# Hand-over from routing to the first expert: split turn of the first gathered tile, and extra PE work in the routing tail

A Trainium2 kernel in raw Bass, reviewed for correctness before it was run.

## The reference

~~~python
import math
import jax, jax.numpy as jnp
from jax import lax
import numpy as np
D_MODEL = 1024
BATCH = 1
SEQ = 512
DEPTH = 1
DEC_BATCH = 1
DEC_SEQ = 32
PAST_LEN = 128
CHUNK = 64
SSM_WIDTH = D_MODEL // 2
SSM_GROUP = 16
SSM_GROUPS = SSM_WIDTH // SSM_GROUP
SSM_STATE = 64
DT_MIN = 1e-3
DT_MAX = 1e-1
POOL_WIDTH = D_MODEL // 2
POOL_WINDOWS = (2, 4, 8, 16)
POOL_GROUPS = len(POOL_WINDOWS)
POOL_GROUP_IN = POOL_WIDTH // POOL_GROUPS
POOL_GROUP_OUT = D_MODEL // POOL_GROUPS
POOL_HIST = max(POOL_WINDOWS) - 1
N_BRANCHES = 2
IN_WIDTH = SSM_WIDTH + POOL_WIDTH + N_BRANCHES * D_MODEL
N_EXPERT_GROUPS = 4
EXPERTS_PER_GROUP = 8
N_EXPERTS = N_EXPERT_GROUPS * EXPERTS_PER_GROUP
TOP_K_INNER = 2
D_EXPERT = D_MODEL // 2
EPS = 1e-6
kernel_name = 'hybrid_s5_pool_hmoe_stream_step'
def _rmsnorm(x, g):
    xf = x.astype(jnp.float32)
    r = lax.rsqrt(jnp.mean(xf * xf, axis=-1, keepdims=True) + EPS)
    return (xf * r * g.astype(jnp.float32)).astype(x.dtype)
def _ssm_discretise(a_re, a_im, log_dt, b_re, b_im):
    lam_re = jnp.minimum(a_re.astype(jnp.float32), -1e-4)
    lam_im = a_im.astype(jnp.float32)
    dt = jnp.exp(log_dt.astype(jnp.float32))[:, None]
    mag = jnp.exp(lam_re * dt)
    ang = lam_im * dt
    abar_re = mag * jnp.cos(ang)
    abar_im = mag * jnp.sin(ang)
    num_re = abar_re - 1.0
    num_im = abar_im
    den = lam_re * lam_re + lam_im * lam_im
    k_re = (num_re * lam_re + num_im * lam_im) / den
    k_im = (num_im * lam_re - num_re * lam_im) / den
    br = b_re.astype(jnp.float32)
    bi = b_im.astype(jnp.float32)
    bbar_re = k_re[..., None] * br - k_im[..., None] * bi
    bbar_im = k_re[..., None] * bi + k_im[..., None] * br
    return abar_re, abar_im, bbar_re, bbar_im
def _scan_combine(e1, e2):
    a1r, a1i, b1r, b1i = e1
    a2r, a2i, b2r, b2i = e2
    ar = a2r * a1r - a2i * a1i
    ai = a2r * a1i + a2i * a1r
    br = a2r * b1r - a2i * b1i + b2r
    bi = a2r * b1i + a2i * b1r + b2i
    return ar, ai, br, bi
def _ssm_branch(u, h0_re, h0_im, abar_re, abar_im, bbar_re, bbar_im, c_re, c_im, d, w_glu_a, w_glu_b):
    b, l, _ = u.shape
    uf = u.astype(jnp.float32).reshape(b, l, SSM_GROUPS, SSM_GROUP)
    bu_re = jnp.einsum('blgp,gnp->blgn', uf, bbar_re)
    bu_im = jnp.einsum('blgp,gnp->blgn', uf, bbar_im)
    h0r = h0_re.astype(jnp.float32)
    h0i = h0_im.astype(jnp.float32)
    bu_re = bu_re.at[:, 0].add(abar_re * h0r - abar_im * h0i)
    bu_im = bu_im.at[:, 0].add(abar_re * h0i + abar_im * h0r)
    a_re = jnp.broadcast_to(abar_re, bu_re.shape)
    a_im = jnp.broadcast_to(abar_im, bu_im.shape)
    _, _, h_re, h_im = lax.associative_scan(_scan_combine, (a_re, a_im, bu_re, bu_im), axis=1)
    y = (jnp.einsum('blgn,gpn->blgp', h_re, c_re.astype(jnp.float32))
         - jnp.einsum('blgn,gpn->blgp', h_im, c_im.astype(jnp.float32))
         + d.astype(jnp.float32) * uf)
    g = jax.nn.gelu(y.reshape(b, l, SSM_WIDTH)).astype(u.dtype)
    out = (g @ w_glu_a) * jax.nn.sigmoid(g @ w_glu_b)
    return out, h_re[:, -1], h_im[:, -1]
def _pool_branch(u, hist, start, pool_w, pool_scale):
    b, l, _ = u.shape
    uf = u.astype(jnp.float32)
    xp = jnp.concatenate([hist.astype(jnp.float32), uf], axis=1)
    cs = jnp.cumsum(xp, axis=1)
    cs0 = jnp.concatenate([jnp.zeros((b, 1, POOL_WIDTH), jnp.float32), cs], axis=1)
    pos = start + jnp.arange(l)
    pooled = []
    for gi, w in enumerate(POOL_WINDOWS):
        c0, c1 = gi * POOL_GROUP_IN, (gi + 1) * POOL_GROUP_IN
        hi = cs0[:, POOL_HIST + 1:, c0:c1]
        lo = cs0[:, POOL_HIST + 1 - w:POOL_HIST + 1 - w + l, c0:c1]
        cnt = jnp.minimum(w, pos + 1).astype(jnp.float32)[None, :, None]
        pooled.append((hi - lo) / cnt)
    pooled = jnp.stack(pooled, axis=2)
    z = (pooled - uf.reshape(b, l, POOL_GROUPS, POOL_GROUP_IN)).astype(u.dtype)
    o = jnp.einsum('blgc,gcd->blgd', z, pool_w).reshape(b, l, D_MODEL) * pool_scale
    return o, xp[:, -POOL_HIST:].astype(u.dtype)
def _hmoe(x, g, w_router_group, w_router_expert, w_gate, w_up, w_down):
    b, l, dm = x.shape
    xn = _rmsnorm(x, g).reshape(b * l, dm)
    n = b * l
    lg = (xn @ w_router_group).astype(jnp.float32)
    pg = jax.nn.softmax(lg, axis=-1)
    grp = jnp.argmax(lg, axis=-1)
    wg = jnp.max(pg, axis=-1)
    le = jnp.einsum('nd,dge->nge', xn, w_router_expert).astype(jnp.float32)
    le_sel = le[jnp.arange(n), grp]
    top_v, top_i = lax.top_k(le_sel, TOP_K_INNER)
    wk = jax.nn.softmax(top_v, axis=-1) * wg[:, None]
    eidx = grp[:, None] * EXPERTS_PER_GROUP + top_i
    combine = jnp.sum(jax.nn.one_hot(eidx, N_EXPERTS, dtype=jnp.float32) * wk[..., None], axis=1)
    y = jnp.zeros((n, dm), jnp.float32)
    for e in range(N_EXPERTS):
        h = jax.nn.silu(xn @ w_gate[e]) * (xn @ w_up[e])
        y = y + combine[:, e:e + 1] * (h @ w_down[e]).astype(jnp.float32)
    return x + y.reshape(b, l, dm).astype(x.dtype)
def setup_inputs(seed: int = 0) -> dict:
    key = jax.random.key(seed)
    ks = jax.random.split(key, 26)
    f32 = jnp.float32
    nrm = lambda k, s, sc: jax.random.normal(k, s, f32) * sc
    n_idx = jnp.arange(SSM_STATE, dtype=f32)
    return {
        'x_prompt': nrm(ks[0], (BATCH, SEQ, D_MODEL), 1.0),
        'x_sample': nrm(ks[1], (DEC_BATCH, DEC_SEQ, D_MODEL), 1.0),
        'state_ssm_re': nrm(ks[2], (DEPTH, DEC_BATCH, SSM_GROUPS, SSM_STATE), 0.1),
        'state_ssm_im': nrm(ks[3], (DEPTH, DEC_BATCH, SSM_GROUPS, SSM_STATE), 0.1),
        'cache_pool': nrm(ks[4], (DEPTH, DEC_BATCH, POOL_HIST, POOL_WIDTH), 1.0),
        'g_mix': 1.0 + nrm(ks[5], (DEPTH, D_MODEL), 0.02),
        'w_in': nrm(ks[6], (DEPTH, D_MODEL, IN_WIDTH), D_MODEL ** -0.5),
        'ssm_a_re': -0.5 + nrm(ks[7], (DEPTH, SSM_GROUPS, SSM_STATE), 0.01),
        'ssm_a_im': math.pi * n_idx + nrm(ks[8], (DEPTH, SSM_GROUPS, SSM_STATE), 0.01),
        'ssm_log_dt': jax.random.uniform(ks[9], (DEPTH, SSM_GROUPS), f32, math.log(DT_MIN), math.log(DT_MAX)),
        'ssm_b_re': nrm(ks[10], (DEPTH, SSM_GROUPS, SSM_STATE, SSM_GROUP), (2 * SSM_GROUP) ** -0.5),
        'ssm_b_im': nrm(ks[11], (DEPTH, SSM_GROUPS, SSM_STATE, SSM_GROUP), (2 * SSM_GROUP) ** -0.5),
        'ssm_c_re': nrm(ks[12], (DEPTH, SSM_GROUPS, SSM_GROUP, SSM_STATE), SSM_STATE ** -0.5),
        'ssm_c_im': nrm(ks[13], (DEPTH, SSM_GROUPS, SSM_GROUP, SSM_STATE), SSM_STATE ** -0.5),
        'ssm_d': nrm(ks[14], (DEPTH, SSM_GROUPS, SSM_GROUP), 1.0),
        'w_glu_a': nrm(ks[15], (DEPTH, SSM_WIDTH, D_MODEL), SSM_WIDTH ** -0.5),
        'w_glu_b': nrm(ks[16], (DEPTH, SSM_WIDTH, D_MODEL), SSM_WIDTH ** -0.5),
        'pool_w': nrm(ks[17], (DEPTH, POOL_GROUPS, POOL_GROUP_IN, POOL_GROUP_OUT), POOL_GROUP_IN ** -0.5),
        'pool_scale': 1.0 + nrm(ks[18], (DEPTH, D_MODEL), 0.02),
        'w_out': nrm(ks[19], (DEPTH, D_MODEL, D_MODEL), D_MODEL ** -0.5),
        'g_ffn': 1.0 + nrm(ks[20], (DEPTH, D_MODEL), 0.02),
        'w_router_group': nrm(ks[21], (DEPTH, D_MODEL, N_EXPERT_GROUPS), D_MODEL ** -0.5),
        'w_router_expert': nrm(ks[22], (DEPTH, D_MODEL, N_EXPERT_GROUPS, EXPERTS_PER_GROUP), D_MODEL ** -0.5),
        'w_exp_gate': nrm(ks[23], (DEPTH, N_EXPERTS, D_MODEL, D_EXPERT), D_MODEL ** -0.5),
        'w_exp_up': nrm(ks[24], (DEPTH, N_EXPERTS, D_MODEL, D_EXPERT), D_MODEL ** -0.5),
        'w_exp_down': nrm(ks[25], (DEPTH, N_EXPERTS, D_EXPERT, D_MODEL), D_EXPERT ** -0.5),
        'g_final': 1.0 + nrm(jax.random.fold_in(key, 99), (D_MODEL,), 0.02),
    }
def reference(x_prompt, x_sample, state_ssm_re, state_ssm_im, cache_pool, g_mix, w_in, ssm_a_re, ssm_a_im,
              ssm_log_dt, ssm_b_re, ssm_b_im, ssm_c_re, ssm_c_im, ssm_d, w_glu_a, w_glu_b, pool_w, pool_scale,
              w_out, g_ffn, w_router_group, w_router_expert, w_exp_gate, w_exp_up, w_exp_down, g_final):
    assert x_sample.shape[1] <= CHUNK
    disc = [_ssm_discretise(ssm_a_re[li], ssm_a_im[li], ssm_log_dt[li], ssm_b_re[li], ssm_b_im[li])
            for li in range(DEPTH)]
    def trunk(x, h_re, h_im, hist, start):
        new_re, new_im, new_hist = [], [], []
        for li in range(DEPTH):
            abar_re, abar_im, bbar_re, bbar_im = disc[li]
            xn = _rmsnorm(x, g_mix[li])
            proj = xn @ w_in[li]
            u_s = proj[..., :SSM_WIDTH]
            u_p = proj[..., SSM_WIDTH:SSM_WIDTH + POOL_WIDTH]
            gate_s = proj[..., SSM_WIDTH + POOL_WIDTH:SSM_WIDTH + POOL_WIDTH + D_MODEL]
            gate_p = proj[..., SSM_WIDTH + POOL_WIDTH + D_MODEL:]
            o_s, hr, hi = _ssm_branch(u_s, h_re[li], h_im[li], abar_re, abar_im, bbar_re, bbar_im,
                                      ssm_c_re[li], ssm_c_im[li], ssm_d[li], w_glu_a[li], w_glu_b[li])
            o_p, nh = _pool_branch(u_p, hist[li], start, pool_w[li], pool_scale[li])
            merged = jax.nn.sigmoid(gate_s) * o_s + jax.nn.sigmoid(gate_p) * o_p
            x = x + merged @ w_out[li]
            x = _hmoe(x, g_ffn[li], w_router_group[li], w_router_expert[li],
                      w_exp_gate[li], w_exp_up[li], w_exp_down[li])
            new_re.append(hr)
            new_im.append(hi)
            new_hist.append(nh)
        return _rmsnorm(x, g_final), jnp.stack(new_re), jnp.stack(new_im), jnp.stack(new_hist)
    bp = x_prompt.shape[0]
    zero_state = jnp.zeros((DEPTH, bp, SSM_GROUPS, SSM_STATE), jnp.float32)
    zero_hist = jnp.zeros((DEPTH, bp, POOL_HIST, POOL_WIDTH), x_prompt.dtype)
    y_prompt, re_p, im_p, hist_p = trunk(x_prompt, zero_state, zero_state, zero_hist, 0)
    y_sample, re_s, im_s, hist_s = trunk(x_sample, state_ssm_re, state_ssm_im, cache_pool, PAST_LEN)
    sd = state_ssm_re.dtype
    cd = cache_pool.dtype
    return (y_prompt, y_sample, re_p.astype(sd), im_p.astype(sd), hist_p.astype(cd),
            re_s.astype(sd), im_s.astype(sd), hist_s.astype(cd))
_drawn_inputs = setup_inputs
def setup_inputs(seed=0):
    import zlib
    import numpy as np
    out = dict(_drawn_inputs(seed))
    spreads = {}
    factors = {'ssm_a_re': 4.435,
     'ssm_c_re': 2.732,
     'pool_scale': 3.183,
     'g_ffn': 3.255,
     'g_final': 2.848}
    for name, (base, spread) in spreads.items():
        noise = np.random.default_rng([zlib.crc32(name.encode()), seed]).standard_normal(out[name].shape)
        drawn = base * np.exp(spread * noise) if base else spread * noise
        out[name] = __import__('jax').numpy.asarray(drawn.astype(out[name].dtype))
    for name, factor in factors.items():
        out[name] = (out[name] * factor).astype(out[name].dtype)
    return out
~~~

## The kernel before

This version passed the check below.

Parts that the change does not touch are left out, as marked.

~~~python
from contextlib import ExitStack
import concourse.bass as bass
from concourse import mybir
ALU = mybir.AluOpType
ACT = mybir.ActivationFunctionType
F32 = mybir.dt.float32
I32 = mybir.dt.int32
X = mybir.AxisListType.X
P = 128
D = 1024
SEQ, DEC = 512, 32
NT = SEQ + DEC
TT = 5
ROWS = [128, 128, 128, 128, 32]
OUT_ORDER = (4, 0, 1, 2, 3)
END_ORDER = (4, 0, 1, 2, 3)
KD = D // P
L = 8
NC = NT // L
PC = SEQ // L
G, N, Q = 32, 64, 16
NJ = G // 2
HIST = 15
WINDOWS = (2, 4, 8, 16)
NE, EG, EI = 32, 4, 8
F = 512
TILE = 64
EXTRA = (NT + TILE - 1) // TILE - 1
EPS = 1e-6
BIG = 3.0e38
NOV = NE * EXTRA * TILE
SKIP = 16384
HALF = NT // 2
SLOT = 4096
UPW = HIST + SEQ + HIST + DEC
SC = NC - PC
HW = NC + 1
O_W = 0
O_CPOW = 3 * SLOT
O_D = O_CPOW + 2 * NJ * 9 * Q
O_F = O_D + 8 * NT
O_XNT = O_F + SLOT
O_SGS = O_XNT + KD * NT
O_XTOK = O_SGS + 8 * NT
O_GB = O_XTOK + TT * D
O_MISC = O_GB + D
O_USQ = O_MISC + 1728
O_V = O_USQ + G * NC
O_UT = O_V + 4 * NT
O_Z = O_UT + 4 * UPW
O_GC = O_Z + 4 * NT
O_WR = O_GC + 2 * L * P
O_FIN = O_WR + 8 * 36
END = O_FIN + P
O_SGP = O_UC = O_XROW = O_D
O_JUNK0 = O_D + 2 * D
O_PROD = O_D + 2 * D
O_TOEP = O_ST = O_TEMP = O_F
O_MT = O_XNT
O_PARROWS = O_SGS
O_SNAT = O_RATE = O_XTOK
O_HSH = O_RATE + NJ * PC
O_RTMP = O_HSH + 2 * NJ * HW
O_COS, O_SIN = O_XTOK + 4 * D, O_XTOK + 5 * D
O_UPT = O_UT
O_POOLW = O_USQ
O_GT = O_V
O_WIN = O_D + 5 * NT
O_HISTROWS = O_USQ + D
O_X2T = O_GC
O_XG, O_XGT, O_GU = O_XTOK, O_XTOK + 2 * D, O_XTOK + 4 * D
O_SILU, O_H, O_YSB = O_GC, O_GC + 512, O_GC + D
RING = (0, SLOT, O_D, O_F, O_SGS, O_USQ, O_UT, 2 * SLOT, O_CPOW, O_XNT)
EARLY = 7
QUARTER = SLOT // 4
NS = len(RING)
NP = NE // 2
M_ID, M_PAR, M_HIST, M_PW, M_A4, M_TMP, M_SS, M_FIN, M_TRI, M_INV, M_MASK, M_EB = (
    0, 128, 228, 288, 576, 640, 1120, 1152, 1280, 1408, 1472, 1504)
M_ONES = 1600
TASKS = [(f"xt{i}", "act") for i in range(TT)] + [("par", "dve"), ("u0", "act"), ("ct", "dve")]
# ... lines 82 to 89 left out
NUM = {name: i for i, (name, _) in enumerate(TASKS)}
def emptied_by(owner, i):
    return sum(1 for _, o in TASKS[:i + 1] if o == owner)
def encoder_step(nc, a, out):
    ctx = ExitStack()
    with ctx:
        arena = ctx.enter_context(nc.sbuf_tensor("arena", [P, END], F32))
        ps = ctx.enter_context(nc.psum_tensor("ps", [P, 8, 512], F32))
        x2_rows = nc.dram_tensor("x2_rows", (NT, D), F32).ap()
        y_parts = nc.dram_tensor("y_parts", (4 * NT, F), F32).ap()
        ov_rows = nc.dram_tensor("ov_rows", (NOV, 4), F32).ap()
        kd = nc.dram_tensor("k_taps", (P, 512), F32).ap()
        def sem(name):
            return ctx.enter_context(nc.semaphore(name))
        def at(offset, words, rows=P, row0=0):
            return arena[row0:row0 + rows, offset:offset + words]
        def misc(offset, words, rows=P, row0=0):
            return at(O_MISC + offset, words, rows, row0)
        def slot(s):
# ... lines 109 to 285 left out
        def _(sp):
            def x_rows_in(i):
                return a["x_prompt"][0, i * P:(i + 1) * P] if i < 4 else a["x_sample"][0]
            for i in range(TT):
                sp.dma_start(x_tok[:ROWS[i], i, :], x_rows_in(i)).then_inc(x_in[i], 16)
            w_in = a["w_in"][0].rearrange("(k p) (b n) -> b p k n", p=P, b=6)
            glu = [a[n][0].rearrange("(k p) n -> p k n", p=P) for n in ("w_glu_a", "w_glu_b")]
# ... lines 293 to 322 left out
            for i in range(TT):
                sp.dma_start(x_tok[:ROWS[i], i, :], x_rows_in(i)).then_inc(x_again, 16)
            sp.dma_start(at(O_CPOW, SLOT).rearrange("p (k n) -> p k n", k=8), w_out[1]).then_inc(w_stream[3], 16)
            sp.wait_ge(emptied["act"], emptied_by("act", NUM["hist"]))
# ... lines 327 to 357 left out
            for q in range(4):
                part = slice(q * QUARTER, (q + 1) * QUARTER)
                for l in (gate_31, up_31):
                    sp.dma_start(ring[l % NS][:, part], experts[l % 3][NE - 1][:, part]).then_inc(last_in[q], 16)
            freed(down_31)
            for q in range(2):
                part = slice(2 * q * QUARTER, 2 * (q + 1) * QUARTER)
                sp.dma_start(ring[down_31 % NS][:, part], experts[2][NE - 1][:, part]).then_inc(last_in[4 + q], 16)
            sp.wait_ge(x2_stored, 16 * TT)
            sp.wait_ge(down_done, NE - 3)
# ... lines 368 to 379 left out
            for par in range(2):
                sp.wait_ge(y_stored[par], 16 * NP)
            for i in END_ORDER:
                src = y_parts[4 * i * P:4 * (i * P + ROWS[i])].rearrange("(t k) n -> t (k n)", k=4)
                sp.dma_start(y_end[i][:ROWS[i]], src).then_inc(y_back[i], 16)
            for n, i in enumerate(END_ORDER):
                sp.wait_ge(final_ready, n + 1)
                dst = out["y_prompt"][0, i * P:(i + 1) * P] if i < 4 else out["y_sample"][0]
                sp.dma_start(dst, x2_end[i][:ROWS[i]]).then_inc(outs_done, 16)
            sp.wait_ge(hist_out, 32)
            sp.wait_ge(outs_done, 16 * (4 + TT))
        @block.gpsimd
        def _(pool):
            done = [0]
            def step(ins):
                done[0] += 1
                ins.then_inc(step_pool, 1)
                pool.wait_ge(step_pool, done[0])
            step(pool.memset(ident, 0.0))
            pool.affine_select(out=ident, in_=ident, compare_op=ALU.not_equal, fill=1.0, base=0,
                               pattern=[[-1, P]], channel_multiplier=1).then_inc(consts, 1)
            step(pool.memset(diag16, 0.0))
# ... lines 402 to 455 left out
            pool.wait_ge(emptied["dve"], emptied_by("dve", NUM["po7"]))
            pool.iota(slot_no, pattern=[[0, 2], [1, TILE]], base=0, channel_multiplier=0,
                      allow_small_or_imprecise_dtypes=True)
            pool.iota(prefer, pattern=[[-1, NE]], base=NE, channel_multiplier=0, allow_small_or_imprecise_dtypes=True)
            pool.iota(ebase, pattern=[[EXTRA * TILE, NE]], base=0, channel_multiplier=0,
                      allow_small_or_imprecise_dtypes=True)
            pool.iota(row_no, pattern=[[4 * P, TT], [2, 2]], base=1, channel_multiplier=4,
                      allow_small_or_imprecise_dtypes=True)
            pool.iota(skip_row, pattern=[[0, 1]], base=SKIP, channel_multiplier=4, allow_small_or_imprecise_dtypes=True)
            step(pool.memset(half_less_1, -1.0))
            pool.memset(half_less_1[64:P], 0.0).then_inc(route_consts, 1)
            for n, i in enumerate(OUT_ORDER):
                pool.wait_ge(x2_ready, 2 * n + 2)
                pool.dma_start(x2_rows[i * P:i * P + ROWS[i]], x_tok[:ROWS[i], i, :]).then_inc(x2_stored, 16)
            def gather(j):
                pool.indirect_dma_start(
                    out=xg[j % 2], out_offset=None, in_=x2_rows,
                    in_offset=bass.IndirectOffsetOnAxis(ap=x_row[:, j:j + 1], axis=0),
                    bounds_check=NT - 1, oob_is_err=False).then_inc(xg_in[j % 2], 16)
            pool.wait_ge(x2_stored, 16 * TT)
            pool.wait_ge(rows_ready, 1)
            for j in range(3):
                if j == 2:
                    pool.wait_ge(xt_done, 1)
                gather(j)
            for e in range(NE):
                j = e // 2 + 3
                if e % 2 == 0 and j < NP:
                    pool.wait_ge(xt_done, j - 1)
                    gather(j)
                pool.wait_ge(y_ready, e + 1)
                pool.indirect_dma_start(
                    out=y_parts, out_offset=bass.IndirectOffsetOnAxis(ap=y_row[:, e:e + 1], axis=0),
                    in_=y_sb[e % 2], in_offset=None, bounds_check=4 * NT - 1, oob_is_err=False).then_inc(y_stored[e % 2], 16)
            def put_entries():
                for par in range(2):
                    pool.wait_ge(y_stored[par], 16 * NP)
                pool.sem_inc(ov_done, 1)
                pool.wait_ge(ov_ready, 1)
                for i in range(TT):
                    for k in range(2):
                        pool.indirect_dma_start(
                            out=ov_rows, out_offset=bass.IndirectOffsetOnAxis(ap=ov_row[:ROWS[i], i, k:k + 1], axis=0),
                            in_=ov_entry[:ROWS[i], i, k, :], in_offset=None,
                            bounds_check=NOV - 1, oob_is_err=False).then_inc(ov_put, 16)
                pool.wait_ge(ov_put, 16 * 2 * TT)
            def more(i, n):
                for half in range(2):
                    pool.dma_start(ov_tab[half * TILE:(half + 1) * TILE], ov_rows[bass.ds(i * TILE, TILE), :]).then_inc(ov_in, 16)
                pool.wait_ge(ov_idx, n)
                pool.sem_inc(ov_seen, 1)
                pool.indirect_dma_start(
                    out=xg[0][0:TILE], out_offset=None, in_=x2_rows,
                    in_offset=bass.IndirectOffsetOnAxis(ap=ov_x_row[0:TILE], axis=0),
                    bounds_check=NT - 1, oob_is_err=False).then_inc(ov_x, 16)
                pool.wait_ge(y_ready, n + NE)
                pool.sem_inc(ov_seen, 1)
                pool.indirect_dma_start(
                    out=y_parts, out_offset=bass.IndirectOffsetOnAxis(ap=ov_y_row, axis=0),
                    in_=y_sb[0], in_offset=None, bounds_check=4 * NT - 1, oob_is_err=False).then_inc(ov_y, 16)
                pool.wait_ge(ov_y, n * 16)
                pool.sem_inc(ov_done, 1)
# ... lines 518 to 521 left out
        def _(act):
            def load(dst, src, s):
                act.dma_start(dst, src).then_inc(s, 16)
            def emptying(ins):
                ins.then_inc(emptied["act"], 1)
            load(g_b, a["g_mix"][0:1].to_broadcast((P, D)), g_in)
            par_dst = [(0, "ssm_a_re"), (16, "ssm_a_im"), (32, "state_ssm_re"), (48, "state_ssm_im")]
            for r, name in par_dst:
                src = a[name][0] if name[:3] == "ssm" else a[name][0, 0]
                load(par_rows[r:r + 16, :], src.rearrange("(j g) n -> j (g n)", g=2), small_in)
            load(dt_rows, a["ssm_log_dt"][0].rearrange("(j g) -> j g", g=2), small_in)
# ... lines 533 to 538 left out
            def square(i):
                act.wait_ge(x_in[i], 16)
                if i:
                    act.wait_ge(squares, i)
                act.activation(junk0[:ROWS[i]], x_tok[:ROWS[i], i, :], ACT.Square,
                               accum_out=ss[:ROWS[i], i:i + 1]).then_inc(squares, 1)
            square(0)
# ... lines 546 to 646 left out
            load(g_b, a["g_final"].rearrange("(o d) -> o d", o=1).to_broadcast((P, D)), g_in)
            def gate_up_out(par, done, scale):
                act.wait_ge(gu_done, done)
                act.activation(gu_rows[par], ps[:, 2 + par, :], ACT.Copy, scale=scale).then_inc(gu_copied, 1)
            def gate(par, turned):
                act.wait_ge(gu_turned, turned)
                src = ps[:, 4 + par, :].rearrange("p (k t) -> p k t", k=4)
                act.activation(silu[par], src[:, :, 0:TILE], ACT.Silu).then_inc(silu_ready, 1)
            act.wait_ge(slot_w_ready, 1)
            for e in range(NE):
# ... lines 657 to 683 left out
        def _(dve):
# ... lines 685 to 705 left out
            taken = [0]
            def empty(ins, read=False):
                taken[0] += 1
                ins.then_inc(emptied["dve"], 1)
# ... lines 710 to 714 left out
            for g in range(2):
                dve.tensor_copy(par_rows[64:80, g * N:(g + 1) * N],
                                dt_rows[:, g:g + 1].to_broadcast((NJ, N))).then_inc(dt_ready, 1)
            dve.wait_ge(g_in, 16)
            for i in range(TT):
# ... lines 720 to 728 left out
                dve.scalar_tensor_tensor(out=xn_row[i % 2][:r], in0=x_tok[:r, i, :], scalar=root_i,
                                         in1=g_b[:r], op0=ALU.mult, op1=ALU.mult).then_inc(xn_ready, 1)
            psum_waits(dve, "par")
            pp = pair(NUM["par"])
            step(dve.tensor_copy(prm, pp[:, 0, 0:100]))
# ... lines 734 to 921 left out
            def scan_half(f):
# ... lines 923 to 927 left out
                for part in range(2):
                    dve.tensor_tensor_scan(flat[part], flat[2], flat[part], 0.0, ALU.mult, ALU.add).then_inc(scanned, 1)
                dve.wait_ge(scanned, 8 * f + 2)
                dve.tensor_tensor(held, v_re, s_j, ALU.mult).then_inc(scanned, 1)
# ... lines 932 to 963 left out
            dve.wait_ge(wr_in, 32)
            dve.tensor_tensor(w_r, w_r, prm[:, 92:100].unsqueeze(2).to_broadcast((P, KD, 36)), ALU.mult).then_inc(wr_ready, 1)
            psum_waits(dve, "fin")
            empty(dve.tensor_copy(fin_rows, pair(NUM["fin"])[0:64, 0, 0:P]))
# ... lines 968 to 1006 left out
            def norm(n):
                i = OUT_ORDER[n]
                r = ROWS[i]
                mean, root_i = ss[:r, i:i + 1], rstd[:r, i:i + 1]
# ... lines 1011 to 1016 left out
            def choose(n):
                i = OUT_ORDER[n]
                r = ROWS[i]
                hot_1, hot_2 = onehot[:r, i, 0, :], onehot[:r, i, 1, :]
# ... lines 1021 to 1029 left out
                tt(lem[:r], lgt[:r, EG:36].rearrange("p (g e) -> p g e", g=EG),
                   gh[:r].unsqueeze(2).to_broadcast((r, EG, EI)), ALU.add)
                def first_max(into, top):
                    step(dve.tensor_reduce(top[:r], lem_f, X, ALU.max))
# ... lines 1034 to 1046 left out
            def slots(n):
                i = OUT_ORDER[n]
                r = ROWS[i]
                dve.wait_ge(chosen_ready, n + 1)
                dve.wait_ge(rank_done, n + 1)
                tt(rank_mul[:r], onehot[:r, i], ps[:r, 7, P:P + NE].unsqueeze(1).to_broadcast((r, 2, NE)), ALU.mult)
                step(dve.tensor_reduce(rank[:r, i], rank_mul[:r], X, ALU.add))
                for k in range(2):
# ... lines 1055 to 1059 left out
            def values(n):
                i = OUT_ORDER[n]
                r = ROWS[i]
                dve.wait_ge(exp_ready, 2 * n + 2)
# ... lines 1064 to 1084 left out
                slots(n - 1)
                values(n - 1)
                residual(n, 1)
                norm(n)
                take_ids(n - 1)
                if n + 1 < TT:
                    take_values(n - 1)
                choose(n)
            slots(TT - 1)
            take_ids(TT - 1)
            ts(unused, ids, 0.0, ALU.is_equal, skip_row, ALU.mult)
            stt(y_row, ids, half_less_1, unused, ALU.add, ALU.add)
            by_pair = y_row.rearrange("p (j two) -> p j two", two=2)
            for half in range(2):
                part = slice(64 * half, 64 * half + 64)
                last = dve.tensor_scalar(x_row[part], by_pair[part, :, half], 2, None, ALU.logical_shift_right)
            last.then_inc(rows_ready, 1)
            take_values(TT - 2)
            values(TT - 1)
            take_values(TT - 1)
            dve.sem_inc(slot_w_ready, 1)
            def x_out(par, turned, t=P):
                dve.wait_ge(xt_done, turned)
                src = ps[:, 0:2, :].rearrange("p h (k t) -> p (h k) t", k=4)
                dve.tensor_tensor(xg_t[par][:, :, 0:t], src[:, :, 0:t], g_x.unsqueeze(2).to_broadcast((P, KD, t)),
                                  ALU.mult).then_inc(xt_ready, 1)
            dve.wait_ge(g_x_in, 16)
            x_out(0, 1)
            dve.wait_ge(count_done, 1)
            step(dve.tensor_copy(counts, ps[:, 7, 256:256 + NE]))
            for j in range(EXTRA):
                ts(used_f[:, :, j], counts[0:1], float(TILE * (j + 1)), ALU.is_gt)
            step(dve.tensor_copy(table[:, 0:NE * EXTRA].rearrange("p (e j) -> p e j", e=NE), used_f))
            step(dve.tensor_reduce(best[0:1], counts[0:1], X, ALU.max))
            ts(best[0:1], best[0:1], float(TILE), ALU.is_gt)
            dve.tensor_copy(table[:, NE * EXTRA:NE * EXTRA + 1], best[0:1]).then_inc(counts_ready, 1)
            dve.wait_ge(counts_ready, 1)
            tt(ov_mul, onehot, ebase.unsqueeze(1).unsqueeze(1).to_broadcast((P, TT, 2, NE)), ALU.mult)
            step(dve.tensor_reduce(ov_f, ov_mul, X, ALU.add))
            stt(ov_f, rank, -float(TILE), ov_f, ALU.add, ALU.add)
            over = ov_entry[:, :, :, 3]
            ts(over, rank, float(TILE), ALU.is_lt, 1048576.0, ALU.mult)
            tt(ov_f, ov_f, over, ALU.add)
            step(dve.tensor_copy(ov_row, ov_f))
            step(dve.tensor_copy(ov_entry[:, :, :, 0], row_no))
            step(dve.tensor_copy(ov_entry[:, :, :, 1], weight))
            dve.tensor_copy(ov_entry[:, :, :, 2], rstd.unsqueeze(2).to_broadcast((P, TT, 2))).then_inc(ov_ready, 1)
            def hidden(par, ready):
                dve.wait_ge(silu_ready, ready)
                src = ps[:, 4 + par, :].rearrange("p (k t) -> p k t", k=4)
                dve.tensor_tensor(h[par], src[:, :, TILE:2 * TILE], silu[par], ALU.mult).then_inc(h_ready, 1)
            def result(par, done, scale):
                dve.wait_ge(down_done, done)
                dve.tensor_scalar(y_sb[par], ps[:, 6 + par, :], scale, None, ALU.mult).then_inc(y_ready, 1)
            for e in range(NE):
                if e >= 2:
                    dve.wait_ge(down_done, e - 1)
                hidden(e % 2, e + 1)
                if e % 2 == 0 and e + 2 < NE:
                    j = e // 2 + 1
                    if j >= 2:
                        dve.wait_ge(gu_done, 2 * j - 2)
                    x_out(j % 2, j + 1)
                if e >= 2:
                    dve.wait_ge(y_stored[e % 2], 16 * (e // 2))
                result(e % 2, e + 1, slot_w[:, 0, e:e + 1])
            def more(i, n):
                dve.wait_ge(ov_in, n * 32)
                dve.tensor_scalar(ov_unused, ov_tab[:, 0:1], 0.0, skip_row, ALU.is_equal, ALU.mult).then_inc(ov_skip, 1)
                dve.wait_ge(ov_skip, n)
                dve.scalar_tensor_tensor(out=ov_y_row, in0=ov_tab[:, 0:1], scalar=half_less_1, in1=ov_unused,
                                         op0=ALU.add, op1=ALU.add).then_inc(ov_y_idx, 1)
                dve.wait_ge(ov_y_idx, n)
                dve.tensor_scalar(ov_x_row, ov_y_row, 2, None, ALU.logical_shift_right).then_inc(ov_idx, 1)
                x_out(0, n + NP, TILE)
                hidden(0, n + NE)
                result(0, n + NE, ov_tab[:, 1:2])
            overflow(dve, more)
            dve.wait_ge(g_in, 32)
            dve.wait_ge(x2_back, 32)
            last = END_ORDER[0]
            dve.wait_ge(y_back[last], 16)
            for k in range(2):
                x_i = x2_end[last][:ROWS[last]]
                dve.tensor_tensor(x_i, x_i, y_end[last][:ROWS[last], k * D:(k + 1) * D], ALU.add).then_inc(sample_sum, 1)
                dve.wait_ge(sample_sum, k + 1)
            for n, i in enumerate(END_ORDER):
                r = ROWS[i]
                dve.wait_ge(squares3, n + 1)
                mean, root_i = ss[:r, i:i + 1], rstd[:r, i:i + 1]
                dve.tensor_scalar(mean, mean, 1.0 / D, EPS, ALU.mult, ALU.add).then_inc(mean3, 1)
                dve.wait_ge(mean3, n + 1)
                dve.wait_ge(root3, n + 1)
                inverse_root(mean, root_i)
                x_i, g_i = (x.rearrange("p (h n) -> p h n", h=2) for x in (x2_end[i][:r], g_b[:r]))
                dve.scalar_tensor_tensor(out=x_i, in0=ps[:r, 2 * i:2 * i + 2, :] if n else x_i, scalar=root_i,
                                         in1=g_i, op0=ALU.mult, op1=ALU.mult).then_inc(final_ready, 1)
        @block.tensor
        def _(pe):
# ... lines 1184 to 1192 left out
            for i in range(TT):
                dst, r = begin(f"xt{i}"), ROWS[i]
                pe.wait_ge(xn_ready, i + 1)
                for k in range(KD):
                    last = pe.transpose(dst[:, k // 4, (k % 4) * P:(k % 4) * P + r],
                                        xn_row[i % 2][:r, k * P:(k + 1) * P], ident[0:r, 0:r])
                end(last)
            pe.wait_ge(small_in, 16 * 9)
            pe.wait_ge(dt_ready, 2)
            dst = begin("par")
            pe.transpose(dst[:, 0, 0:100], par_rows, ident[0:100, 0:100])
            for g in range(4):
                last = pe.transpose(dst[:, 0, 128 + 15 * g:143 + 15 * g], cache_rows[:, g * P:(g + 1) * P],
                                    ident[0:HIST, 0:HIST])
            end(last)
            pe.wait_ge(emptied["act"], emptied_by("act", NUM["xt4"]))
# ... lines 1209 to 1215 left out
            def arrived(b):
                pe.wait_ge(w_stream[b % 3], 16 * (b // 3 + 1))
                return w_slot(b % 3, 4 if b in (6, 7) else 8)
            w = arrived(0)
            project("u0", w, xn_t, 0, KD)
            pe.wait_ge(c_loaded, 16 * 8)
            dst = begin("ct")
            for n in range(4):
                last = pe.transpose(dst[:, 0, n * P:(n + 1) * P], c_in[:, n * P:(n + 1) * P], ident)
            end(last)
            for m in range(1, 4):
                project(f"u{m}", w, xn_t, m, KD)
            for b in (1, 2):
                w = arrived(b)
                for m in range(4):
                    project(f"gs{m + 4 * (b - 1)}", w, xn_t, m, KD)
            dst = begin("kt")
            pe.wait_ge(bbd_ready, 4)
# ... lines 1234 to 1241 left out
            for r in range(4):
                dst = begin(f"st{r}")
                for n in range(8):
                    last = pe.transpose(dst[:, n // 4, (n % 4) * P:(n % 4 + 1) * P],
                                        s_nat[:, (8 * r + n) * P:(8 * r + n + 1) * P], ident)
                end(last)
            pe.wait_ge(emptied["act"], emptied_by("act", NUM["u3"]))
            for r in range(4):
                dst = begin(f"uc{r}")
                for hh in range(2):
                    for b in range(4):
                        frames = u_t[:, b, :].rearrange("p (c s) -> p s c", s=L)[:, 2 * r + hh, :]
                        last = pe.transpose(dst[0:NC, hh, b * P:(b + 1) * P], frames, ident)
                end(last)
            w_up = arrived(3)
# ... lines 1257 to 1326 left out
            for m in range(4, 8):
                project(f"gp{m}", w_gp[1], xn_t, m - 4, KD)
            w_a, w_b = arrived(6), arrived(7)
            pe.wait_ge(emptied["dve"], emptied_by("dve", NUM["gt3"]))
            pe.wait_ge(pw_in, 16)
            pe.wait_ge(z_ready, 4)
            for m in range(8):
# ... lines 1334 to 1336 left out
                for hh in range(2):
                    last = pe.matmul(dst[:, hh, 0:HALF], pool_w[:, g * 256 + (m % 2) * P:g * 256 + (m % 2) * P + P],
                                     z_t[:, g, hh * HALF:(hh + 1) * HALF], start=True, stop=True)
                end(last)
            w0 = arrived(8)
            pe.wait_ge(w_stream[3], 16)
            w1 = at(O_CPOW, SLOT).rearrange("p (k n) -> p k n", k=8)
            pe.wait_ge(merged, 8)
            def out_part(n, part):
                i, half = OUT_ORDER[n], part // 4
                for k in (2 * (part % 4), 2 * (part % 4) + 1):
                    last = pe.matmul(ps[:, 2 * (n % 2) + half, :], m_t[:, k, i * P:(i + 1) * P], (w0, w1)[half][:, k, :],
                                     start=(k == 0), stop=(k == 7))
                if part % 4 == 3:
                    last.then_inc(out_done, 1)
            def turn_x2(n, half):
                i = OUT_ORDER[n]
                r = ROWS[i]
                pe.wait_ge(x2_ready, 2 * n + half + 1)
                if n:
                    pe.wait_ge(x2t_ready, 2 * n)
                for k in range(4):
                    last = pe.transpose(ps[:, 4 + half, k * P:k * P + r], x_tok[:r, i, (4 * half + k) * P:(4 * half + k + 1) * P],
                                        ident[0:r, 0:r])
                last.then_inc(x2_turned, 1)
            def logits(n, half):
                r = ROWS[OUT_ORDER[n]]
                pe.wait_ge(x2t_ready, 2 * n + half + 1)
                if n:
                    pe.wait_ge(val_taken, min(n, TT - 2))
                for k in range(4 * half, 4 * half + 4):
                    last = pe.matmul(ps[:r, 6, 0:36], x2_t[n % 2][:, k, 0:r], w_r[:, k, :], start=(k == 0), stop=(k == KD - 1))
                if half:
                    last.then_inc(lg_done, 1)
            def ranks(n):
                r = ROWS[OUT_ORDER[n]]
                pe.wait_ge(chosen_ready, n + 1)
                if n:
                    pe.wait_ge(before_ready, n)
                last = pe.matmul(ps[:r, 7, P:P + NE], tri[:r, :r], chosen[n % 2][:r], start=True, stop=(n == 0))
                if n:
                    last = pe.matmul(ps[:r, 7, P:P + NE], ones[:, :r], before, start=False, stop=True)
                last.then_inc(rank_done, 1)
            def slot_ids(n):
                r = ROWS[OUT_ORDER[n]]
                pe.wait_ge(hot_ready, n + 1)
                for k in range(2):
# ... lines 1384 to 1386 left out
            def slot_values(n):
                r = ROWS[OUT_ORDER[n]]
                pe.wait_ge(val_ready, n + 1)
                if n:
# ... lines 1391 to 1396 left out
            pe.wait_ge(consts, 2)
            r = ROWS[OUT_ORDER[0]]
            for k in range(8):
                for g in range(4):
                    last = pe.matmul(ps[g * r:(g + 1) * r, 0, 0:256], m_t[:, k, OUT_ORDER[0] * P:OUT_ORDER[0] * P + r],
                                     (w0, w1)[g // 2][:, k, g % 2 * 256:(g % 2 + 1) * 256], start=(k == 0), stop=(k == 7))
            last.then_inc(out_done, 2)
            for n in range(1, TT):
                if n >= 2:
                    pe.wait_ge(x2_ready, 2 * n - 2)
                out_part(n, 0)
                turn_x2(n - 1, 0)
                turn_x2(n - 1, 1)
                out_part(n, 1)
                if n >= 2:
                    slot_values(n - 2)
                out_part(n, 2)
                logits(n - 1, 0)
                logits(n - 1, 1)
                for part in (3, 4, 5):
                    out_part(n, part)
                ranks(n - 1)
                out_part(n, 6)
                if n == TT - 1:
                    turn_x2(n, 0)
                out_part(n, 7)
                slot_ids(n - 1)
            logits(TT - 1, 0)
            turn_x2(TT - 1, 1)
            logits(TT - 1, 1)
            ranks(TT - 1)
            slot_values(TT - 2)
            slot_ids(TT - 1)
            slot_values(TT - 1)
            def turn_x(par, rows):
                blocks = xg[par].rearrange("t (q k) -> t k q", k=KD)
                for k in range(KD):
                    turned = (ps[:, k // 4, (k % 4) * P:(k % 4) * P + rows], blocks[0:rows, k, :], ident[0:rows, 0:rows])
                    if rows == P or k:
                        last = pe.transpose(*turned)
                    else:
                        last = pe.matmul(*turned, start=True, stop=True)
                last.then_inc(xt_done, 1)
            def gate_up(par, x_t, w_gate, w_up, pieces=False):
                for k in range(KD):
                    if pieces and k % 2 == 0:
                        pe.wait_ge(last_in[k // 2], 32)
                    for n, w in enumerate((w_gate, w_up)):
                        last = pe.matmul(ps[n * TILE:(n + 1) * TILE, 2 + par, :], x_t[:, k, :], w[:, k, :],
                                         start=(k == 0), stop=(k == KD - 1))
                last.then_inc(gu_done, 1)
            def turn_gate_up(par):
                blocks = gu_rows[par].rearrange("t (q k) -> t k q", k=4)
                for k in range(4):
                    last = pe.transpose(ps[:, 4 + par, k * P:(k + 1) * P], blocks[:, k, :], ident)
                last.then_inc(gu_turned, 1)
            def down(par, w_down, pieces=False):
                for k in range(4):
                    if pieces and k % 2 == 0:
                        pe.wait_ge(last_in[4 + k // 2], 16)
                    for half in range(2):
                        last = pe.matmul(ps[half * TILE:(half + 1) * TILE, 6 + par, :], h[par][:, k, :],
                                         w_down[:, k, half * F:(half + 1) * F], start=(k == 0), stop=(k == 3))
                last.then_inc(down_done, 1)
            def weights(e, kind):
                view, arrived_at, count = expert_w(e, kind)
                if e + 1 < NE:
                    pe.wait_ge(arrived_at, count)
                return view
            pe.wait_ge(xg_in[0], 16)
            turn_x(0, P)
            pe.wait_ge(rows_ready, 1)
            pe.wait_ge(before_ready, TT)
            pe.matmul(ps[:, 7, 256:256 + NE], ones, before, start=True, stop=True).then_inc(count_done, 1)
            for e in range(NE + 1):
                if e < NE:
                    pe.wait_ge(xt_ready, e // 2 + 1)
                    if e >= 2:
                        pe.wait_ge(gu_copied, e - 1)
                    gate_up(e % 2, xg_t[e // 2 % 2][:, :, e % 2 * TILE:(e % 2 + 1) * TILE], weights(e, 0), weights(e, 1), e + 1 == NE)
                    if e % 2 and e + 1 < NE:
                        j = e // 2 + 1
                        pe.wait_ge(xg_in[j % 2], 16 * (j // 2 + 1))
                        turn_x(j % 2, P)
                if e:
                    pe.wait_ge(h_ready, e)
                    if e >= 3:
                        pe.wait_ge(y_ready, e - 2)
                    if e == 1:
                        pe.wait_ge(slot_w_ready, 1)
                    if e == 2:
                        pe.wait_ge(counts_ready, 1)
                    down((e - 1) % 2, weights(e - 1, 2), e == NE)
                if e < NE:
                    pe.wait_ge(gu_copied, e + 1)
                    if e >= 2:
                        pe.wait_ge(h_ready, e - 1)
                    turn_gate_up(e % 2)
            pe.wait_ge(y_ready, NE)
            pe.wait_ge(counts_ready, 1)
            def more(i, n):
                pe.wait_ge(ov_x, n * 16)
                turn_x(0, TILE)
                pe.wait_ge(xt_ready, n + NP)
                pe.wait_ge(ov_w, n * 48)
                gate_up(0, xg_t[0][:, :, 0:TILE], ring[0].rearrange("p (k n) -> p k n", k=KD),
                        ring[1].rearrange("p (k n) -> p k n", k=KD))
                pe.wait_ge(gu_copied, n + NE)
                turn_gate_up(0)
                pe.wait_ge(h_ready, n + NE)
                down(0, ring[2].rearrange("p (k n) -> p k n", k=4))
            overflow(pe, more)
            pe.wait_ge(x2_back, 32)
            def add(i, part, first, end):
                for half in range(2):
                    last = pe.matmul(ps[:, 2 * i + half, :], ident, part[:, half * F:(half + 1) * F], start=first, stop=end)
                return last
            for i in END_ORDER[1:]:
                if i == 3:
                    pe.wait_ge(y_all, 1)
                add(i, x2_end[i], True, False)
            for i in END_ORDER[1:]:
                pe.wait_ge(y_back[i], 16)
                add(i, y_end[i][:, 0:D], False, False)
                add(i, y_end[i][:, D:2 * D], False, True).then_inc(sum_done, 1)
_INS = ["x_prompt", "x_sample", "state_ssm_re", "state_ssm_im", "cache_pool", "g_mix", "w_in", "ssm_a_re",
        "ssm_a_im", "ssm_log_dt", "ssm_b_re", "ssm_b_im", "ssm_c_re", "ssm_c_im", "ssm_d", "w_glu_a", "w_glu_b",
        "pool_w", "pool_scale", "w_out", "g_ffn", "w_router_group", "w_router_expert", "w_exp_gate", "w_exp_up",
        "w_exp_down", "g_final"]
_OUTS = [("y_prompt", (1, SEQ, D)), ("y_sample", (1, DEC, D)), ("re_p", (1, 1, G, N)), ("im_p", (1, 1, G, N)),
         ("hist_p", (1, 1, HIST, 512)), ("re_s", (1, 1, G, N)), ("im_s", (1, 1, G, N)), ("hist_s", (1, 1, HIST, 512))]
def kernel(**inputs):
# ... lines 1529 to 1531 left out
    from concourse.bass_utils import run_bass_kernel_spmd as _run
    nc = _bacc.Bacc("TRN2", target_bir_lowering=False, num_devices=1)
    arrays, args, outs = {}, {}, {}
    for name in _INS:
        arr = _np.ascontiguousarray(inputs[name])
        arrays[f"in_{name}"] = arr
        args[name] = nc.dram_tensor(f"in_{name}", arr.shape, _mybir.dt.from_np(arr.dtype), kind="ExternalInput").ap()
    for name, shape in _OUTS:
        outs[name] = nc.dram_tensor(f"out_{name}", shape, F32, kind="ExternalOutput").ap()
# ... lines 1541 to 1544 left out
~~~

## The change

The first expert needs only the first 64 rows of the first gathered pair. The turn and the scaling of that tile are therefore split in two, so that expert 0's gate and up matmuls start earlier and the second half is turned behind them. The counts on `xt_done` and `xt_ready` move by one to match. Throw-away matmuls into an idle PSUM bank fill the PE's waits at the end of routing, so that its clock stays up when the expert loop begins.

~~~diff
--- before.py
+++ after.py
@@ -475,14 +475,14 @@
             pool.wait_ge(x2_stored, 16 * TT)
             pool.wait_ge(rows_ready, 1)
             for j in range(3):
                 if j == 2:
-                    pool.wait_ge(xt_done, 1)
+                    pool.wait_ge(xt_done, 2)
                 gather(j)
             for e in range(NE):
                 j = e // 2 + 3
                 if e % 2 == 0 and j < NP:
-                    pool.wait_ge(xt_done, j - 1)
+                    pool.wait_ge(xt_done, j)
                     gather(j)
                 pool.wait_ge(y_ready, e + 1)
                 pool.indirect_dma_start(
                     out=y_parts, out_offset=bass.IndirectOffsetOnAxis(ap=y_row[:, e:e + 1], axis=0),
@@ -1102,15 +1102,16 @@
             take_values(TT - 2)
             values(TT - 1)
             take_values(TT - 1)
             dve.sem_inc(slot_w_ready, 1)
-            def x_out(par, turned, t=P):
+            def x_out(par, turned, t=P, t0=0):
                 dve.wait_ge(xt_done, turned)
                 src = ps[:, 0:2, :].rearrange("p h (k t) -> p (h k) t", k=4)
-                dve.tensor_tensor(xg_t[par][:, :, 0:t], src[:, :, 0:t], g_x.unsqueeze(2).to_broadcast((P, KD, t)),
+                part = slice(t0, t0 + t)
+                dve.tensor_tensor(xg_t[par][:, :, part], src[:, :, part], g_x.unsqueeze(2).to_broadcast((P, KD, t)),
                                   ALU.mult).then_inc(xt_ready, 1)
             dve.wait_ge(g_x_in, 16)
-            x_out(0, 1)
+            x_out(0, 1, TILE)
             dve.wait_ge(count_done, 1)
             step(dve.tensor_copy(counts, ps[:, 7, 256:256 + NE]))
             for j in range(EXTRA):
                 ts(used_f[:, :, j], counts[0:1], float(TILE * (j + 1)), ALU.is_gt)
@@ -1128,8 +1129,9 @@
             step(dve.tensor_copy(ov_row, ov_f))
             step(dve.tensor_copy(ov_entry[:, :, :, 0], row_no))
             step(dve.tensor_copy(ov_entry[:, :, :, 1], weight))
             dve.tensor_copy(ov_entry[:, :, :, 2], rstd.unsqueeze(2).to_broadcast((P, TT, 2))).then_inc(ov_ready, 1)
+            x_out(0, 2, TILE, TILE)
             def hidden(par, ready):
                 dve.wait_ge(silu_ready, ready)
                 src = ps[:, 4 + par, :].rearrange("p (k t) -> p k t", k=4)
                 dve.tensor_tensor(h[par], src[:, :, TILE:2 * TILE], silu[par], ALU.mult).then_inc(h_ready, 1)
@@ -1143,9 +1145,9 @@
                 if e % 2 == 0 and e + 2 < NE:
                     j = e // 2 + 1
                     if j >= 2:
                         dve.wait_ge(gu_done, 2 * j - 2)
-                    x_out(j % 2, j + 1)
+                    x_out(j % 2, j + 2)
                 if e >= 2:
                     dve.wait_ge(y_stored[e % 2], 16 * (e // 2))
                 result(e % 2, e + 1, slot_w[:, 0, e:e + 1])
             def more(i, n):
@@ -1155,9 +1157,9 @@
                 dve.scalar_tensor_tensor(out=ov_y_row, in0=ov_tab[:, 0:1], scalar=half_less_1, in1=ov_unused,
                                          op0=ALU.add, op1=ALU.add).then_inc(ov_y_idx, 1)
                 dve.wait_ge(ov_y_idx, n)
                 dve.tensor_scalar(ov_x_row, ov_y_row, 2, None, ALU.logical_shift_right).then_inc(ov_idx, 1)
-                x_out(0, n + NP, TILE)
+                x_out(0, n + NP + 1, TILE)
                 hidden(0, n + NE)
                 result(0, n + NE, ov_tab[:, 1:2])
             overflow(dve, more)
             dve.wait_ge(g_in, 32)
@@ -1420,20 +1422,27 @@
                 if n == TT - 1:
                     turn_x2(n, 0)
                 out_part(n, 7)
                 slot_ids(n - 1)
+            def keep_busy(times):
+                for _ in range(times):
+                    pe.matmul(ps[:, 3, :], ident, x_tok[:, OUT_ORDER[1], 0:F], start=True, stop=True)
             logits(TT - 1, 0)
             turn_x2(TT - 1, 1)
             logits(TT - 1, 1)
+            keep_busy(4)
             ranks(TT - 1)
             slot_values(TT - 2)
             slot_ids(TT - 1)
+            keep_busy(3)
             slot_values(TT - 1)
-            def turn_x(par, rows):
+            keep_busy(2)
+            def turn_x(par, rows, row0=0, after_register=False):
                 blocks = xg[par].rearrange("t (q k) -> t k q", k=KD)
+                part = slice(row0, row0 + rows)
                 for k in range(KD):
-                    turned = (ps[:, k // 4, (k % 4) * P:(k % 4) * P + rows], blocks[0:rows, k, :], ident[0:rows, 0:rows])
-                    if rows == P or k:
+                    turned = (ps[:, k // 4, (k % 4) * P + row0:(k % 4) * P + row0 + rows], blocks[part, k, :], ident[part, part])
+                    if k or not after_register:
                         last = pe.transpose(*turned)
                     else:
                         last = pe.matmul(*turned, start=True, stop=True)
                 last.then_inc(xt_done, 1)
@@ -1463,18 +1472,20 @@
                 if e + 1 < NE:
                     pe.wait_ge(arrived_at, count)
                 return view
             pe.wait_ge(xg_in[0], 16)
-            turn_x(0, P)
+            turn_x(0, TILE)
             pe.wait_ge(rows_ready, 1)
             pe.wait_ge(before_ready, TT)
             pe.matmul(ps[:, 7, 256:256 + NE], ones, before, start=True, stop=True).then_inc(count_done, 1)
             for e in range(NE + 1):
                 if e < NE:
-                    pe.wait_ge(xt_ready, e // 2 + 1)
+                    pe.wait_ge(xt_ready, e + 1 if e < 2 else e // 2 + 2)
                     if e >= 2:
                         pe.wait_ge(gu_copied, e - 1)
                     gate_up(e % 2, xg_t[e // 2 % 2][:, :, e % 2 * TILE:(e % 2 + 1) * TILE], weights(e, 0), weights(e, 1), e + 1 == NE)
+                    if e == 0:
+                        turn_x(0, TILE, TILE)
                     if e % 2 and e + 1 < NE:
                         j = e // 2 + 1
                         pe.wait_ge(xg_in[j % 2], 16 * (j // 2 + 1))
                         turn_x(j % 2, P)
@@ -1495,10 +1506,10 @@
             pe.wait_ge(y_ready, NE)
             pe.wait_ge(counts_ready, 1)
             def more(i, n):
                 pe.wait_ge(ov_x, n * 16)
-                turn_x(0, TILE)
-                pe.wait_ge(xt_ready, n + NP)
+                turn_x(0, TILE, 0, True)
+                pe.wait_ge(xt_ready, n + NP + 1)
                 pe.wait_ge(ov_w, n * 48)
                 gate_up(0, xg_t[0][:, :, 0:TILE], ring[0].rearrange("p (k n) -> p k n", k=KD),
                         ring[1].rearrange("p (k n) -> p k n", k=KD))
                 pe.wait_ge(gu_copied, n + NE)
~~~

## The check

The check is the build for the chip, then a run in the instruction-level simulator with its race detector on. The run must end, and the outputs must be finite and agree with the reference within bounds. The ways it can end:

A. it passes
B. a data race: two accesses to the same memory (SBUF, PSUM or DRAM) that nothing orders, a PSUM bank conflict among them
C. a semaphore race: a wait that different increments can meet, or an increment or clear that is not ordered with a wait and can change what the wait sees
D. deadlock or hang: instructions wait on each other for ever, whether the build finds the cycle, the simulator stops, or the run times out
E. NaN or inf turns up in an output or on the way
F. wrong values: finite, but they differ from the reference by more than the check allows
G. a read of memory that was never written or still holds another tile's data, or an access out of bounds
H. the build refuses the kernel: no space, an operand or instruction that the hardware rules do not allow, or a check of the builder such as low-precision accumulation
I. the chip stops the program with an error

## The review, before the run

**Counts on `xt_done`.** `turn_x(0, TILE)` gives 1, and `turn_x(0, TILE, TILE)` at e = 0 gives 2. The turns at odd e from 1 to 29 give 3 to 17, which is NP + 1.
- The gather of j = 2 refills `xg[0]` and waits for 2, so both halves have been turned.
- The gather of j ≥ 3 waits for j. The turn of pair j - 2 raises the count to exactly j.
- DVE waits for 1, 2, then j + 2, and overflow waits for n + NP + 1. All agree.

**Counts on `xt_ready`.** The two half `x_out` calls give 1 and 2, and pair j gives j + 2, up to 17. PE waits for 1 at e = 0, 2 at e = 1, then `e // 2 + 2`. Overflow waits for n + NP + 1. All agree.

**Banks 0 and 1.** The second half turn writes columns 64:128 of each block. Before it, PE has waited for `xt_ready` ≥ 1, so DVE's read of the first half is over. `turn_x(1, P)` at e = 1 follows the wait for 2. No PE write meets a DVE read in one bank.

**Deadlock.** The second `x_out` needs only gate_up of e = 0 and the turn behind it. Neither depends on later DVE work, and `count_done` is raised before the loop. Safe.

**Shapes.** `blocks[64:128]` and `ident[64:128, 64:128]` start on the same partition, and the block is an identity. The output is [128, 64]. The overflow path keeps its matmul for k = 0 through `after_register`. `xg_t` columns 64:128 are written apart from the columns that gate_up of expert 0 reads.

**`keep_busy`, destination.** It writes `ps[:, 3, :]`. The last visible reader of bank 3 is the residual of n = 3. PE waited for that through `turn_x2(3, 1)`, which needs `x2_ready` ≥ 8. The next writer is `gate_up(1)`, also on PE and with `start=True`. Safe.

**`keep_busy`, source: the place of least trust.** It streams `x_tok[:, OUT_ORDER[1], 0:F]`. `OUT_ORDER[1]` is 0, so this is words 0 to 511 from `O_XTOK`, on all 128 partitions. All of them are written, so NaN is not the worry.

`O_XG, O_XGT, O_GU = O_XTOK, O_XTOK + 2 * D, O_XTOK + 4 * D` puts the two gather buffers over `x_tok` rows 0 and 1. The definition of `xg` is left out. With two buffers of D words each, these words belong to `xg[0]`. Even if the pair were swapped, one of the first two gathers would cover them, and neither waits for `xt_done`.

The gathers wait for `x2_stored` and `rows_ready` only. DVE raises `rows_ready` after `take_ids(TT - 1)`, which needs the result of `slot_ids(TT - 1)`. Taking the three calls in turn:
- `keep_busy(4)` stands before `ranks(TT - 1)`. PE order and `rank_done` put it before `rows_ready`. Safe.
- `keep_busy(3)` stands after `slot_ids(TT - 1)`. Nothing that leads to `rows_ready` waits for it.
- `keep_busy(2)` stands after `slot_values(TT - 1)`, which waits for `val_ready` of the last tile. DVE runs `values(TT - 1)` after `last.then_inc(rows_ready, 1)`. These reads therefore begin only after the gather has been allowed to start.

PE's `wait_ge(xg_in[0], 16)` comes after all three calls, and Pool waits for no PE event after `slot_ids(TT - 1)` before `gather(0)`. The PE reads and the indirect DMA's writes of the same SBUF words are thus unordered. The Trainium skill's page "DMA: Bandwidth & Descriptors" makes the full completion count the sign that data has landed, and PE has not taken that wait yet.

The product in bank 3 is discarded, so the numbers would survive. The race detector judges the accesses and not the use of the result. The earlier version had no such overlap, because its last PE reads of `x_tok`, in `turn_x2`, precede the routing chain that leads to `rows_ready`.

**Left open.** Hidden SP or ACT lines that wait on `xt_done` or `xt_ready` would now pass one step early. None is visible.

Chances: A 8%, B 86%, C 1%, D 1%, E 1%, F 1%, G 1%, H 1%, I 0%.

Forecast: B.

## The result

The version failed with a data race.

~~~text
RaceCondition: Single-core race (core 0)
WRITE(arena) without proper synchronization with prior op READ(arena) which is PE instruction #1120, but this WRITE is only synchronized with PE instructions through #1113. The current op is SDMA packets on SWDGE queue 0 (qPoolDynamic) engines 0,1,2,3,4,5,6,7,8,9,10,11,12,13,14,15 (#39 on engine 0).
Prior Instruction I-4389 :  PE Matmult out=[dt.float32@ps_set+1536:[[4096, 128], [1, 512]]] in=[dt.float32@arena_set+34048:[[53208, 128], [1, 512]], dt.float32@arena_set+40192:[[53208, 128], [1, 128]]] start_tensor_calc=True stop_tensor_calc=True tile_size=(128, 128) tile_position=(0, 0) 
Current Instruction I-656 :  PL DMACopy out=[dt.float32@arena_set+34048:[[53208, 128], [1, 1024]]] in=[dt.float32@x2_rows_set:[[1024, 544], [1, 1024]], dt.int32@arena_set+50685:[[53208, 128], [1, 1]], R[Pool_val_543_654]] queue=qPoolDynamic mode=Copy oob_is_err=False cce_op=AluOpType.bypass single_packet=False ant_dge_precooked=False  update:S[xg_in0]+=16
~~~

## The repair

A later version passed the same check. Against the failing version:

~~~diff
--- before.py
+++ after.py
@@ -1419,19 +1419,19 @@
                     out_part(n, part)
                 ranks(n - 1)
                 out_part(n, 6)
                 if n == TT - 1:
                     turn_x2(n, 0)
                 out_part(n, 7)
                 slot_ids(n - 1)
             def keep_busy(times):
                 for _ in range(times):
-                    pe.matmul(ps[:, 3, :], ident, x_tok[:, OUT_ORDER[1], 0:F], start=True, stop=True)
+                    pe.matmul(ps[:, 3, :], ident, x_tok[:, OUT_ORDER[0], 0:F], start=True, stop=True)
             logits(TT - 1, 0)
             turn_x2(TT - 1, 1)
             logits(TT - 1, 1)
             keep_busy(4)
             ranks(TT - 1)
             slot_values(TT - 2)
             slot_ids(TT - 1)
             keep_busy(3)
             slot_values(TT - 1)
~~~

## Why

**The words.** The constants give `O_XTOK` = 34048, and `O_XG` equals `O_XTOK`. The added matmul streams `x_tok[:, OUT_ORDER[1], 0:F]`. `OUT_ORDER[1]` is 0, so it reads words 34048 to 34559 on all 128 partitions. The tool prints exactly that input, `arena_set+34048:[[53208, 128], [1, 512]]`. Its other input, 40192, is `O_MISC`, where `M_ID` is 0. The output, `ps_set+1536`, is bank 3 (3 × 512). The prior instruction is therefore a `keep_busy` matmul.

The current instruction writes 1024 words from the same 34048 and updates `xg_in0`. It is an indirect gather into `xg[0]`. The x rows of tile 0 and the first gather buffer are the same words.

**The order of events.** Pool issues `gather(0)` after only two waits:
- `pool.wait_ge(x2_stored, 16 * TT)`
- `pool.wait_ge(rows_ready, 1)`

DVE raises `rows_ready` after `take_ids(TT - 1)`, which takes what PE produces in `slot_ids(TT - 1)`. PE work up to that point is ordered before the gather, and later PE work is not. In PE's program order `keep_busy(4)` comes before `ranks(TT - 1)`, so it is covered. `keep_busy(3)` comes after `slot_ids(TT - 1)`, and `keep_busy(2)` after `slot_values(TT - 1)`. Nothing on the way to `rows_ready` waits for either.

The message says the same thing: the read is PE instruction #1120, and the write is synchronised only through #1113. PE's own `pe.wait_ge(xg_in[0], 16)` comes after all three calls. It orders PE's later reads behind the gather, and does not hold the gather behind these earlier reads.

**The repair.** One line changes. `OUT_ORDER[0]` is 4, so the matmuls now read from `O_XTOK + 4 * D` = 38144, words 38144 to 38655. The gather buffers start at 34048 and end before `O_XGT` = 36096, so no gather touches the new source.

38144 is also `O_GU`, where ACT later writes `gu_rows`. That write follows `act.wait_ge(gu_done, done)`, and `gu_done` is raised by PE's `gate_up`, which stands after every `keep_busy` call. The PSUM page of the Trainium skill states that matmuls start and complete in program order. The new reads are therefore finished before ACT may write. This cures the race rather than hiding it: the source no longer shares words with a buffer that another engine may already fill.

The repair leaves the other edits alone. The split `turn_x` and `x_out`, the counts on `xt_done` and `xt_ready`, the `after_register` flag and the use of bank 3 all stand, and that version passed.

**Not settled.** The message does not say which of the two later calls holds #1120. Tile 4 loads only 32 rows, so partitions 32 to 127 of the new source hold something older. The shown code does not say which write filled them. The pass shows that the check raised no objection, and the product is discarded anyway. Whether the extra matmuls help the PE clock is not shown.

## On a chip

On the shown code the race would probably leave the outputs unharmed: the DMA's write is unaffected by the read, and the product goes only to bank 3, which `gate_up` overwrites with `start=(k == 0)` before ACT reads it. The skill's SBUF page adds that DMA and engine accesses use separate ports and do not contend for them, which says nothing of the order in which they reach the same words. No chip run is shown.

## The review in hindsight

The forecast was right, in letter and in cause. The deciding step was to take the three `keep_busy` calls one by one against the chain to `rows_ready`: "Nothing that leads to `rows_ready` waits for it." Together with the alias of `O_XG` on `O_XTOK`, that gave both sides of the pair the tool later named. It also separated the safe call, `keep_busy(4)`, from the other two.

One sentence goes further than the code. The review says that the reads of `keep_busy(2)` "begin only after the gather has been allowed to start". The gather also waits for `x2_stored`, so `rows_ready` alone does not release it. The lines show that the two are unordered, which is enough for a race, but they do not show which comes first.

## What to carry to other kernels

A read whose result is thrown away is still an access. When filler work is added, look up which buffer shares its source words, who writes that buffer next, and which waits release that writer. Then find the last instruction on the filler's engine that those waits cover: they do not order any filler after it. Look for a source whose next writer waits for an increment carried by a later instruction of the same engine that completes after the filler, as the `gate_up` matmul that raises `gu_done` does here. The filler's destination and the earlier writers of its source need the same check.
